# A change to a kernel

A Trainium2 kernel in Tile for eight cores. Each change is traced through the code before it is run; then its result is given, and at the end why.

## The inputs

From the reference program:

~~~python
D_MODEL = 1024
BATCH = 1
SEQ = 1024
DEPTH = 2
N_MIXERS = 2
HEAD_DIM = 64
ROPE_THETA = 500000.0
ROT_DIM = HEAD_DIM // 4
DIL_GROUPS = ((128, 1), (512, 4), (2048, 16))
DIL_HEADS = 4
N_DIL_HEADS = len(DIL_GROUPS) * DIL_HEADS
DIL_WIDTH = N_DIL_HEADS * HEAD_DIM
WIN_BLOCK = 64
MEM_LEN = 256
MEM_HEADS = 4
MEM_WIDTH = MEM_HEADS * HEAD_DIM
MLA_HEADS = 8
MLA_NOPE = 64
MLA_ROPE = 32
MLA_V = 64
Q_LORA = 256
KV_LORA = 128
MLA_Q_BLOCK = 128
N_GROUPS = 4
EXPERTS_PER_GROUP = 8
N_EXPERTS = N_GROUPS * EXPERTS_PER_GROUP
TOP_K = 2
D_EXPERT = 512
MOE_BLOCK = 128
LN_EPS = 1e-5
RMS_EPS = 1e-6
NEG_INF = -1e30
ALPHA = (2 * DEPTH) ** 0.25
BETA = (8 * DEPTH) ** -0.25
N_A_LAYERS = (DEPTH + 1) // 2
N_B_LAYERS = DEPTH // 2
A_IN_WIDTH = 3 * DIL_WIDTH + MEM_WIDTH
B_IN_WIDTH = Q_LORA + KV_LORA + MLA_ROPE + MEM_WIDTH
A_OUT_IN = DIL_HEADS * HEAD_DIM + MEM_WIDTH
B_OUT_IN = MLA_HEADS * MLA_V + MEM_WIDTH
kernel_name = "hybrid_dilated_mla_hmoe_encoder"
def setup_float32(seed: int = 0) -> dict:
    key = jax.random.key(0)
    ks = iter(jax.random.split(key, 32))
    def nrm(shape, scale):
        return jax.random.normal(next(ks), shape, jnp.float32) * scale
    D = D_MODEL
    return {
        "x": nrm((BATCH, SEQ, D), 1.0),
        "mem": nrm((BATCH, MEM_LEN, D), 1.0),
        "a_w_in": nrm((N_A_LAYERS, D, A_IN_WIDTH), D ** -0.5),
        "a_w_out": nrm((N_A_LAYERS, A_OUT_IN, D), A_OUT_IN ** -0.5 * BETA),
        "b_w_in": nrm((N_B_LAYERS, D, B_IN_WIDTH), D ** -0.5),
        "b_q_norm": 1.0 + nrm((N_B_LAYERS, Q_LORA), 0.02),
        "b_w_qb": nrm((N_B_LAYERS, Q_LORA, MLA_HEADS * (MLA_NOPE + MLA_ROPE)), Q_LORA ** -0.5),
        "b_kv_norm": 1.0 + nrm((N_B_LAYERS, KV_LORA), 0.02),
        "b_w_kvb": nrm((N_B_LAYERS, KV_LORA, MLA_HEADS * (MLA_NOPE + MLA_V)), KV_LORA ** -0.5),
        "b_w_out": nrm((N_B_LAYERS, B_OUT_IN, D), B_OUT_IN ** -0.5 * BETA),
        "mem_w_kv": nrm((DEPTH, D, 2 * MEM_WIDTH), D ** -0.5),
        "ln_mix_g": 1.0 + nrm((DEPTH, D), 0.02),
        "ln_mix_b": nrm((DEPTH, D), 0.02),
        "ln_ffn_g": 1.0 + nrm((DEPTH, D), 0.02),
        "ln_ffn_b": nrm((DEPTH, D), 0.02),
        "router_w_grp": nrm((DEPTH, D, N_GROUPS), D ** -0.5),
        "router_b_grp": nrm((DEPTH, N_GROUPS), 0.01),
        "router_w_exp": nrm((DEPTH, D, N_EXPERTS), D ** -0.5),
        "router_b_exp": nrm((DEPTH, N_EXPERTS), 0.01),
        "exp_w_gate": nrm((DEPTH, N_EXPERTS, D, D_EXPERT), D ** -0.5),
        "exp_w_up": nrm((DEPTH, N_EXPERTS, D, D_EXPERT), D ** -0.5),
        "exp_w_down": nrm((DEPTH, N_EXPERTS, D_EXPERT, D), D_EXPERT ** -0.5 * BETA),
    }
def setup_float32(seed=0):
    import zlib
    import numpy as np
    out = dict(_drawn_inputs(seed))
    spreads = {}
    factors = {'b_q_norm': 8.0, 'b_kv_norm': 8.0, 'router_b_grp': 7.754, 'router_b_exp': 7.27}
    for name, (base, spread) in spreads.items():
        noise = np.random.default_rng([zlib.crc32(name.encode()), seed]).standard_normal(out[name].shape)
        drawn = base * np.exp(spread * noise) if base else spread * noise
        out[name] = __import__('jax').numpy.asarray(drawn.astype(out[name].dtype))
    for name, factor in factors.items():
        out[name] = (out[name] * factor).astype(out[name].dtype)
    return out
def setup_inputs():
    return {k: jnp.asarray(v).astype(jnp.bfloat16) for k, v in setup_float32(0).items()}
~~~

## The kernel

This version passes the check below. Parts that the changes do not touch are left out, as marked.

~~~python
import math
from contextlib import ExitStack
import numpy as np
import concourse.bass as bass
from concourse import mybir
BF = mybir.dt.bfloat16
HF = mybir.dt.float16
F32 = mybir.dt.float32
U32 = mybir.dt.uint32
I32 = mybir.dt.int32
AF = mybir.ActivationFunctionType
ALU = mybir.AluOpType
AX = mybir.AxisListType
NEG = -1e30
ALPHA = 4.0 ** 0.25
C = 16
POS = 256
G8 = [list(range(8))]
DBG = False
def input_shard_spec():
    return {}
def _consts():
# ... lines 23 to 59 left out
    c["iotac"] = POS + np.tile(np.arange(1, C + 1, dtype=np.float32), (128, 32))
    return c
def kernel(tc, ins, outs):
    with ExitStack() as es:
        _body(tc, ins, outs[0], es)
def _body(tc, ins, out, es):
    nc = tc.nc
    import ml_dtypes
    cst = {}
    for k, v in _consts().items():
        f = np.float32 if k in ("iota32", "ropek") else (np.float16 if k in ("ropeq", "ropeo", "triu", "iotac") else ml_dtypes.bfloat16)
        cst[k] = nc.inline_tensor(np.ascontiguousarray(v.astype(f)), name="cst_" + k)
    def dump(name, ap):
        if DBG:
            d = nc.dram_tensor("dbg_" + name, list(ap.shape), ap.dtype, kind="ExternalOutput")
            nc.sync.dma_start(out=d[:], in_=ap)
    per = es.enter_context(tc.sbuf_pool(name="per", bufs=1))
    wk = es.enter_context(tc.sbuf_pool(name="wk", bufs=2))
    wx = es.enter_context(tc.sbuf_pool(name="wx", bufs=3))
    ps = es.enter_context(tc.psum_pool(name="ps", bufs=2))
    def pa(shape, dt=F32, name="pa"):
        return ps.tile(shape, dt, tag="a", name=name)
    def pb(shape, dt=F32, name="pb"):
        return ps.tile(shape, dt, tag="b", name=name)
    def pbig(shape, dt=F32, name="pbig"):
        return ps.tile(shape, dt, tag="big", name=name)
    def P1(shape, dt=BF, name=None):
        return per.tile(shape, dt, name=name)
    flip = [0]
    def evac(out_, in_):
        flip[0] ^= 1
        if flip[0]:
            nc.vector.tensor_copy(out=out_, in_=in_)
        else:
            nc.scalar.activation(out=out_, in_=in_, func=AF.Copy)
    def mm(o, l, r, start, stop, sk=False):
        nc.tensor.matmul(o, lhsT=l, rhs=r, start=start, stop=stop, skip_group_check=sk)
    def after(ins_, other, sync=False):
        kind = mybir.DependencyClass.Sync if sync else mybir.DependencyClass.NoSync
        tc.add_manual_dep(ins_.ins, other.ins.name, mybir.DependencyInfo(kind, mybir.DependencyReason.DATA), reason="load order")
    chain = []
    def paced(out_, in_, first=None):
        d = nc.sync.dma_start(out=out_, in_=in_)
        if len(chain) > 1:
            after(d, chain[-2], True)
        if chain:
            after(d, chain[-1])
        chain.append(d)
        return d
    phA = ExitStack()
    pA = phA.enter_context(tc.sbuf_pool(name="pA", bufs=1))
    ident = P1([128, 128], name="ident")
    nc.scalar.dma_start(out=ident[:], in_=cst["ident"][:])
    phS = ExitStack()
    pS = phS.enter_context(tc.sbuf_pool(name="pS", bufs=1))
    wA = pS.tile([128, 8, 2560], BF, name="wA")
    wa = ins["a_w_in"][0].rearrange("(k p) f -> p k f", p=128)
    def ldw(eng, c0, c1, ka=0, kb=8):
        d = eng.dma_start(out=wA[:, ka:kb, c0:c1], in_=wa[:, ka:kb, c0:c1])
        if eng is nc.sync:
            after(d, xod)
    ldw(nc.scalar, 768, 1536, 0, 2)
    pid = nc.partition_id()
    h = pid // 2
    u = pid % 2
    x = ins["x"][0]
    xo = wk.tile([128, 1024], BF, tag="xres", name="xo")
    nc.sync.dma_start(out=xo[0:64], in_=x[bass.ds(pid * 64, 64), :])
    xod = nc.sync.dma_start(out=xo[64:128], in_=x[bass.ds(pid * 64 + 512, 64), :])
    ldw(nc.scalar, 768, 1536, 2, 5)
    ldw(nc.scalar, 768, 1536, 5, 8)
    identh = P1([128, 128], HF, name="identh")
    nc.vector.tensor_copy(out=identh[:], in_=ident[:])
    rot = P1([128, 128], name="rot")
    after(nc.sync.dma_start(out=rot[:], in_=cst["rot"][:]), xod)
    ropa = pS.tile([128, 2, 128], HF, name="ropa")
    nc.gpsimd.memset(ropa[:, 0, :], 1.0)
    nc.gpsimd.memset(ropa[:, 1, :], 0.0)
    for b in (0, 64):
        nc.sync.dma_start(out=ropa[b:b + 16, :, :], in_=cst["ropeo"][bass.ds(pid, 1)].rearrange("o p c f -> p (o c) f"))
    ldw(nc.sync, 2048, 2560)
    ldw(nc.sync, 0, 768, 0, 4)
    ldw(nc.sync, 0, 768, 4, 8)
    ldw(nc.sync, 1536, 2048, 0, 4)
    ldw(nc.sync, 1536, 2048, 4, 8)
    memin = pA.tile([128, 2, 1024], BF, name="memin")
    nc.sync.dma_start(out=memin[:], in_=ins["mem"][0].rearrange("(a p) d -> p a d", p=128))
    wm0 = pA.tile([128, 8, 2, 64], BF, name="wm0")
    wm = ins["mem_w_kv"][0].rearrange("(k p) f -> p k f", p=128)
    nc.sync.dma_start(out=wm0[:, :, 0, :], in_=wm[:, :, bass.ds(h * 64, 64)])
    nc.sync.dma_start(out=wm0[:, :, 1, :], in_=wm[:, :, bass.ds(h * 64 + 256, 64)])
    masks = pA.tile([128, 4, 256], BF, name="masks")
    nc.sync.dma_start(out=masks[:], in_=cst["masks"][bass.ds(u, 1)].rearrange("o p (m f) -> p (o m) f", m=4))
    wm1 = []
    for i in range(2):
        t = pA.tile([128, 4, 512], BF, name="wm1_%d" % i)
        nc.sync.dma_start(out=t[:], in_=ins["mem_w_kv"][1].rearrange("(k p) f -> p k f", p=128)[:, 4 * i:4 * i + 4, :])
        wm1.append(t)
    triu = P1([128, 128], HF, name="triu")
    nc.sync.dma_start(out=triu[:], in_=cst["triu"][:])
    iota32 = P1([128, 32], F32, name="iota32")
    nc.sync.dma_start(out=iota32[:], in_=cst["iota32"][:])
    iotac = P1([128, 32, C], HF, name="iotac")
    nc.sync.dma_start(out=iotac[:], in_=cst["iotac"][:].rearrange("p (e j) -> p e j", j=C))
    iotau = P1([128, 32], U32, name="iotau")
    nc.vector.tensor_copy(out=iotau[:], in_=iota32[:])
    ones = P1([128, 128], name="ones")
    nc.vector.memset(ones[:], 1.0)
    mhalf = P1([128, 1], F32, name="mhalf")
    nc.gpsimd.memset(mhalf[:], -0.5)
    lnp = {}
    wr = {}
    br = {}
    def load_layer(l):
        for nm in ("ln_mix_g", "ln_mix_b", "ln_ffn_g", "ln_ffn_b"):
            t = wk.tile([128, 1024], BF, tag=nm, name=nm, bufs=1)
            nc.sync.dma_start(out=t[:], in_=ins[nm][l:l + 1, :].broadcast_to([128, 1024]))
            lnp[nm, l] = t
        t = wk.tile([128, 8, 40], BF, tag="wr", name="wr")
        nc.gpsimd.memset(t[:, :, 4:8], 0.0)
        nc.sync.dma_start(out=t[:, :, 0:4], in_=ins["router_w_grp"][l].rearrange("(k p) f -> p k f", p=128))
        nc.sync.dma_start(out=t[:, :, 8:40], in_=ins["router_w_exp"][l].rearrange("(k p) f -> p k f", p=128))
        wr[l] = t
        t = wk.tile([1, 40], BF, tag="br", name="br")
        nc.gpsimd.memset(t[:, 4:8], NEG)
        nc.sync.dma_start(out=t[:, 0:4], in_=ins["router_b_grp"][l:l + 1, :])
        nc.sync.dma_start(out=t[:, 8:40], in_=ins["router_b_exp"][l:l + 1, :])
        br[l] = t
    load_layer(0)
    wE = {}
    pX = [None]
    def load_experts(l, es_, gate=None):
        for e in es_:
            pool = wx if e < 3 else pX[0]
            a = pool.tile([128, 8, 512], BF, tag="wg", name="wg")
            b = pool.tile([128, 8, 512], BF, tag="wu", name="wu")
            d = pool.tile([128, 4, 1024], BF, tag="wd", name="wd")
            for t, nm in ((a, "exp_w_gate"), (b, "exp_w_up"), (d, "exp_w_down")):
                n = t.shape[1] // 2
                src = ins[nm][l, bass.ds(pid * 4 + e, 1)].rearrange("o (k p) f -> p (o k) f", p=128)
                if gate is not None:
                    nc.vector.tensor_copy(out=t[0:1, 0, 0:1], in_=gate)
                    gate = None
                for i in range(2):
                    paced(t[:, n * i:n * i + n], src[:, n * i:n * i + n])
            wE[l, e] = (a, b, d)
    def xpose8(src, dst, dt=BF):
        p = pa([128, 8, 128], dt, "tp")
        for k in range(8):
            nc.tensor.transpose(p[:, k, :], src[:, 128 * k:128 * k + 128], (ident if dt == BF else identh)[:])
        evac(dst[:, 0:4], p[:, 0:4])
        evac(dst[:, 4:8], p[:, 4:8])
    def exchange(outs_, parts, pat, repeat=False):
        with tc.collective(replica_groups=G8, shared_outs=outs_, sems=len(outs_)) as cc:
            incs = []
            for sem, o, part in zip(cc.sems, outs_, parts):
                kw = {"repeat": pat} if repeat else {"rearrange": pat}
                incs.append(cc.remote_dma_broadcast_einops(o, part(), remote_sem=sem, **kw))
            for sem, o, inc in zip(cc.sems, outs_, incs):
                cc.wait_inc(sem, inc, acquire=[o])
    def a2a(o, i, pat, repeat=False):
        exchange([o], [lambda: i], pat, repeat)
    A2A = "R p S f -> S p R f"
    xaT = pS.tile([128, 8, 128], BF, name="xaT")
    xpose8(xo[:], xaT[:])
    skv = pS.tile([128, 4, 2, 2, 128], HF, name="skv")
    sq = pS.tile([128, 4, 2, 2, 64], HF, name="sq")
    sv = pS.tile([128, 4, 2, 128], HF, name="sv")
    qz = pA.tile([128, 4, 512], HF, name="qz")
    nc.gpsimd.memset(qz[:], 0.0)
    def proj(c0, c1):
        p = pb([128, 4, 128], F32, "proj")
        for hh in range(4):
            for k in range(8):
                for i, c in enumerate((c0, c1)):
                    mm(p[64 * i:64 * i + 64, hh, :], wA[:, k, c + 64 * hh:c + 64 * hh + 64], xaT[:, k, :], k == 0, k == 7, True)
        return p
    def halves(ap):
        return ap.rearrange("p h (w i) -> p h w i", w=2)
    def rope(p, dst, rows):
        raw = pS.tile([128, 4, 128], HF, tag="ropr", name="ropr", bufs=2)
        nc.scalar.activation(out=raw[0:rows], in_=p[0:rows], func=AF.Copy)
        if rows < 128:
            nc.scalar.activation(out=dst[rows:128], in_=halves(p[rows:128]), func=AF.Copy)
        r = pb([128, 4, 128], F32, "rot")
        mm(r[0:rows], rot[0:rows, 0:rows], raw[0:rows], True, True)
        t = pS.tile([128, 4, 128], HF, tag="ropt", name="ropt", bufs=2)
        nc.vector.tensor_tensor(out=t[0:rows], in0=r[0:rows], in1=ropa[0:rows, 1, :].unsqueeze(1).to_broadcast([rows, 4, 128]), op=ALU.mult)
        nc.vector.tensor_tensor(out=raw[0:rows], in0=raw[0:rows], in1=ropa[0:rows, 0, :].unsqueeze(1).to_broadcast([rows, 4, 128]), op=ALU.mult)
        nc.vector.tensor_tensor(out=dst[0:rows], in0=halves(raw[0:rows]), in1=halves(t[0:rows]), op=ALU.add)
    rk = pA.tile([128, 8, 2, 128], HF, name="rk")
    rq = pA.tile([128, 8, 2, 64], HF, name="rq")
    rv = pA.tile([128, 8, 128], HF, name="rv")
    def make_k():
        for t, (c0, c1) in enumerate(((768, 1024), (1280, 2048))):
            p = proj(c0, c1)
            d = halves(skv[:, :, 0, t, :])
            rope(p[:], d, 128 if t == 0 else 64)
            for w in range(2):
                nc.vector.tensor_copy(out=skv[:, :, 1, t, 64 * w:64 * w + 64], in_=d[:, :, 1 - w, :])
        return skv[:].rearrange("p h u t f -> p (h u) (t f)")
    def make_q():
        for t, (c0, c1) in enumerate(((0, 256), (512, 2304))):
            p = proj(c0, c1)
            rope(p[:], sq[:, :, :, t, :], 128 if t == 0 else 64)
        return sq[:].rearrange("p h w t f -> p (h w) (t f)")
    def make_v():
        p = proj(1536, 1792)
        nc.scalar.activation(out=sv[:, :, 0, :], in_=p[:], func=AF.Copy)
        for w in range(2):
            nc.vector.tensor_copy(out=sv[:, :, 1, 64 * w:64 * w + 64], in_=p[:, :, 64 - 64 * w:128 - 64 * w])
        return sv[:].rearrange("p h u f -> p (h u) f")
    exchange([rk[:].rearrange("p r t f -> p r (t f)"), rq[:].rearrange("p r t f -> p r (t f)"), rv[:]], [make_k, make_q, make_v], A2A)
    phS.close()
    pV = phA.enter_context(tc.sbuf_pool(name="pV", bufs=1))
    awo = pV.tile([128, 4, 1024], BF, name="awo")
    nc.sync.dma_start(out=awo[0:64], in_=ins["a_w_out"][0, 0:256, :].rearrange("(h p) d -> p h d", p=64))
    nc.sync.dma_start(out=awo[64:128], in_=ins["a_w_out"][0, 256:512, :].rearrange("(h p) d -> p h d", p=64))
    load_experts(0, [0, 1, 2])
    vm = pA.tile([128, 2, 128], HF, name="vm")
    nc.gpsimd.memset(vm[:, :, 0:64], 1.0)
    kmT = pA.tile([128, 256], HF, name="kmT")
    nc.gpsimd.memset(kmT[0:64, :], 0.0)
    memT = pA.tile([128, 8, 256], BF, name="memT")
    for a in range(2):
        xpose8(memin[:, a, :], memT[:, :, 128 * a:128 * a + 128])
    p = pb([128, 256], F32, "pkm")
    for k in range(8):
        mm(p[64:128, :], wm0[:, k, 0, :], memT[:, k, :], k == 0, k == 7)
    evac(kmT[64:128, :], p[64:128, :])
    p = pb([128, 2, 64], F32, "pvm")
    for a in range(2):
        for k in range(8):
            mm(p[:, a, :], memT[:, k, 128 * a:128 * a + 128], wm0[:, k, 1, :], k == 0, k == 7)
    evac(vm[:, :, 64:128], p[:])
    km1 = P1([128, 2, 256], HF, name="km1")
    p = pb([128, 2, 256], F32, "pk1")
    for t in range(2):
        for k in range(8):
            mm(p[:, t, :], wm1[k // 4][:, k % 4, 128 * t:128 * t + 128], memT[:, k, :], k == 0, k == 7)
    evac(km1[:], p[:])
    vm1 = P1([128, 2, 256], HF, name="vm1")
    p = pb([128, 2, 256], F32, "pv1")
    for t in range(2):
        for k in range(8):
            mm(p[:, t, :], memT[:, k, 128 * t:128 * t + 128], wm1[k // 4][:, k % 4, 256:512], k == 0, k == 7)
    evac(vm1[:], p[:])
    kT = pA.tile([128, 2, 1088], HF, name="kT")
    for t in range(2):
        evac(kT[:, t, 64:1088].rearrange("p (w r i) -> p r w i", w=2, r=8), rk[:, :, t, :].rearrange("p r (w i) -> p r w i", w=2))
    nc.vector.tensor_copy(out=kT[:, 0, 0:64], in_=kT[:, 0, 1024:1088])
    for g in range(4):
        b = 64 * (g % 2)
        evac(qz[b:b + 64, g, :].rearrange("p (r i) -> p r i", r=8), rq[b:b + 64, :, g // 2, :])
    vT = pA.tile([128, 1088], HF, name="vT")
    evac(vT[:, 64:1088].rearrange("p (w r i) -> p r w i", w=2, r=8), rv[:].rearrange("p r (w i) -> p r w i", w=2))
    nc.vector.tensor_copy(out=vT[:, 0:64], in_=vT[:, 1024:1088])
    nm = pV.tile([128, 4, 4], BF, name="nm")
# ... lines 318 to 320 left out
    def mk(j):
        return masks[:, 0 if j == 0 else (2 if j == 3 else 1), :]
# ... lines 323 to 345 left out
    v0 = pV.tile([128, 5, 128], HF, name="v0")
    v1 = pV.tile([128, 8, 128], HF, name="v1")
    v2 = pV.tile([128, 8, 128], HF, name="v2")
# ... lines 349 to 364 left out
    nMz = pV.tile([128, 512], BF, name="nMz")
    nc.gpsimd.memset(nMz[:], 0.0)
    ones0 = pV.tile([128, 128], BF, name="ones0")
    nc.gpsimd.memset(ones0[:], 0.0)
    nc.gpsimd.memset(ones0[0:1], 1.0)
    zero = pV.tile([128, 128], BF, name="zero")
    nc.gpsimd.memset(zero[:], 0.0)
    rowt = pV.tile([1, 512], F32, name="rowt")
# ... lines 373 to 388 left out
    pm = pV.tile([128, 2, 512], HF, name="pm")
# ... lines 390 to 395 left out
    snd = pV.tile([128, 8, 64], HF, name="snd")
# ... lines 397 to 400 left out
    rec = pV.tile([128, 512], F32, name="rec")
    nc.vector.reciprocal(out=rec[0:64], in_=am[0:64])
    nc.vector.scalar_tensor_tensor(out=sndv[64:128], in0=am[64:128], scalar=1.0 / ALPHA, in1=rec[0:64], op0=ALU.mult, op1=ALU.mult)
    p0 = pV.tile([128, 4, 2, 128], HF, name="p0")
# ... lines 405 to 412 left out
    p1 = pV.tile([128, 4, 2, 128], HF, name="p1")
# ... lines 414 to 421 left out
    p2 = pV.tile([128, 8, 2, 32], HF, name="p2")
# ... lines 423 to 442 left out
    dr = pV.tile([128, 512], F32, name="dr")
    nc.scalar.activation(out=dr[64:65], in_=ac[64:65], func=AF.Copy)
    one = pV.tile([128, 1], F32, name="one")
    nc.gpsimd.memset(one[:], 1.0)
    dc = pa([128, 4], F32, "dc")
    for j in range(4):
        mm(dc[:, j:j + 1], dr[64:65, 128 * j:128 * j + 128], one[64:65], True, True)
    rc = pV.tile([128, 4], F32, name="rc")
    nc.vector.reciprocal(out=rc[:], in_=dc[:])
    rch = pV.tile([128, 4], HF, name="rch")
    nc.vector.tensor_scalar(out=rch[:], in0=rc[:], scalar1=1.0 / ALPHA, scalar2=None, op0=ALU.mult)
    rb = pb([128, 512], F32, "rb")
    for j in range(4):
        mm(rb[0:64, 128 * j:128 * j + 128], rch[:, j:j + 1].to_broadcast([128, 64]), identh[:], True, True)
    acs = pV.tile([64, 512], F32, name="acs")
    nc.scalar.activation(out=acs[:], in_=ac[0:64], func=AF.Copy)
    nc.vector.tensor_tensor(out=sndv[0:64], in0=rb[0:64], in1=acs[:], op=ALU.mult)
    dump("snd", snd[:])
    rcvA = P1([128, 8, 64], HF, name="rcvA")
    a2a(rcvA[:], snd[:], A2A)
    def resid(ypsum, x_):
        for b in range(2):
            mm(ypsum[:, b, :], (ident if x_.dtype == BF else identh)[:], x_[:, 512 * b:512 * b + 512], True, False)
    def layernorm(ypsum, l, which, odt=HF):
        g = lnp[f"ln_{which}_g", l]
        b = lnp[f"ln_{which}_b", l]
        s = wk.tile([128, 1024], F32, tag="lns", name="lns", bufs=1)
        st = wk.tile([128, 2, 6], F32, tag="lnst", name="lnst")
        for i in range(2):
            nc.vector.bn_stats(out=st[:, i, :], in_=ypsum[:, i, :])
        mv = wk.tile([128, 2], F32, tag="lnmv", name="lnmv")
        nc.vector.bn_aggr(out=mv[:], in_=st[:])
        rs = wk.tile([128, 1], F32, tag="lnrs", name="lnrs")
        ve = wk.tile([128, 1], F32, tag="lnve", name="lnve")
        nc.vector.tensor_scalar(out=ve[:], in0=mv[:, 1:2], scalar1=1e-5 / ALPHA ** 2, scalar2=None, op0=ALU.add)
        nc.gpsimd.tensor_tensor(out=rs[:], in0=ve[:], in1=mhalf[:], op=ALU.pow)
        xr = wk.tile([128, 1024], odt, tag="xres", name="xn")
        for i in range(2):
            c = slice(512 * i, 512 * i + 512)
            nc.vector.scalar_tensor_tensor(out=s[:, c], in0=ypsum[:, i, :], scalar=mv[:, 0:1], in1=g[:, c], op0=ALU.subtract, op1=ALU.mult)
        u = wk.tile([128, 512], HF, tag="lnu", name="lnu", bufs=1)
        nc.scalar.activation(out=u[:], in_=s[:, 512:1024], func=AF.Copy, scale=rs[:, 0:1])
        nc.vector.scalar_tensor_tensor(out=xr[:, 0:512], in0=s[:, 0:512], scalar=rs[:, 0:1], in1=b[:, 0:512], op0=ALU.mult, op1=ALU.add)
        nc.vector.tensor_tensor(out=xr[:, 512:1024], in0=u[:], in1=b[:, 512:1024], op=ALU.add)
        return xr
    def small(shape, dt, name):
        return wk.tile(shape, dt, tag=name, name=name, bufs=1)
    gate = [None]
    late = []
    def moe(xb, l, hook=None):
        with tc.sbuf_pool(name="pM", bufs=1) as pM:
            return moe_(xb, l, pM, hook)
    def moe_(xb, l, pM, hook):
        xoT = small([128, 8, 128], HF, "xoT")
        xpose8(xb[:], xoT[:], HF)
        pl = pb([128, 40], F32, "pl")
        for k in range(8):
            mm(pl[:], xoT[:, k, :], wr[l][:, k, :], k == 0, False)
        mm(pl[:], ones[0:1, :], br[l][:], False, True)
        g8 = small([128, 8], F32, "g8")
        gi = small([128, 8], U32, "gi")
        nc.vector.max_with_indices(out_max=g8[:], out_indices=gi[:], in_=pl[:, 0:8])
        gne = small([128, 4], F32, "gne")
        nc.vector.tensor_tensor(out=gne[:], in0=iotau[:, 0:4], in1=gi[:, 0:1].to_broadcast([128, 4]), op=ALU.not_equal)
        t32 = small([128, 4, 8], F32, "t32")
        nc.vector.scalar_tensor_tensor(out=t32[:], in0=gne[:].unsqueeze(2).to_broadcast([128, 4, 8]), scalar=NEG, in1=pl[:, 8:40].rearrange("p (g e) -> p g e", e=8), op0=ALU.mult, op1=ALU.add)
        e8 = small([128, 8], F32, "e8")
        ei = small([128, 8], U32, "ei")
        nc.vector.max_with_indices(out_max=e8[:], out_indices=ei[:], in_=t32[:].rearrange("p g e -> p (g e)"))
        m0 = small([128, 32], F32, "m0")
        nc.vector.tensor_tensor(out=m0[:], in0=iotau[:], in1=ei[:, 0:1].to_broadcast([128, 32]), op=ALU.is_equal)
        m1 = small([128, 32], F32, "m1")
        nc.vector.tensor_tensor(out=m1[:], in0=iotau[:], in1=ei[:, 1:2].to_broadcast([128, 32]), op=ALU.is_equal)
        M = small([128, 32], BF, "M")
        nc.vector.tensor_tensor(out=M[:], in0=m0[:], in1=m1[:], op=ALU.add)
        pp = pb([128, 2, 32], F32, "pp")
        mm(pp[:, 0, :], triu[:], M[:], True, True)
        mm(pp[:, 1, :], ones[:], M[:], True, True)
        Pm = small([128, 32, C], HF, "Pm")
        Pe = Pm[:].rearrange("p (s e) j -> p s (e j)", e=4)
        for q in range(2):
            nc.vector.tensor_tensor(
                out=Pm[:].rearrange("p (s e) j -> p s e j", e=4)[:, :, 2 * q:2 * q + 2, :],
                in0=iotac[:].rearrange("p (s e) j -> p s e j", e=4)[:, :, 2 * q:2 * q + 2, :],
                in1=pp[:, 0, :].rearrange("p (s e) -> p s e", e=4)[:, :, 2 * q:2 * q + 2].unsqueeze(3).to_broadcast([128, 8, 2, C]), op=ALU.is_equal)
        ng = small([128, 1], F32, "ng")
        gex = small([128, 4], F32, "gex")
        gs = small([128, 1], F32, "gs")
        NE = 4 * C
        dsnd = pM.tile([128, 2, 8, 8, 2 * C], HF, tag="xs", name="dsnd")
        drcv = pM.tile([128, 2, 8, 8, 2 * C], HF, tag="drcv", name="drcv")
        def dispatch(q):
            for kk in range(4):
                d = (pa if kk % 2 else pb)([128, 2, 8, 2 * C], F32, "disp")
                for i in range(2):
                    k = 2 * kk + i
                    mm(d[:, i], xb[:, 128 * k:128 * k + 128], Pe[:, :, 2 * C * q:2 * C * q + 2 * C], True, True)
                evac(dsnd[:, q, :, 2 * kk:2 * kk + 2, :].rearrange("p s i f -> p i s f"), d[:])
            return dsnd[:, q].rearrange("p s k f -> p s (k f)")
        exchange([drcv[:, q].rearrange("p r k f -> p r (k f)") for q in range(2)], [lambda: dispatch(0), lambda: dispatch(1)], A2A)
        cnt = small([128, 32], F32, "cnt")
        nc.vector.tensor_copy(out=cnt[:], in_=pp[:, 1, :])
# ... lines 545 to 556 left out
        nr = nc.values_load(rg[0:1, 0:1], min_val=0, max_val=16)
# ... lines 558 to 577 left out
        WT = small([128, 4, 128], HF, "WT")
# ... lines 579 to 582 left out
        fw = [pM.tile([128, 8, 512], BF, tag="fg", name="fg"), pM.tile([128, 8, 512], BF, tag="fu", name="fu"), pM.tile([128, 4, 1024], BF, tag="fd", name="fd")]
        def load_over(eng, fx):
            for t in fw:
                nc.gpsimd.tensor_copy(out=t[0:1, 0, 0:1], in_=drcv[0:1, 1, 7, 7, 0:1])
            for t, nm in zip(fw, ("exp_w_gate", "exp_w_up", "exp_w_down")):
                eng.dma_start(out=t[:], in_=ins[nm][l, bass.ds(fx, 1)].rearrange("o (k p) f -> p (o k) f", p=128))
        def ffn_over():
            fs = small([128, 32], F32, "fs")
            fv = small([128, 1], F32, "fv")
            nc.vector.tensor_scalar(out=fs[:], in0=iota32[:], scalar1=cx[:, 0:1], scalar2=None, op0=ALU.is_equal)
            nc.vector.tensor_tensor(out=fs[:], in0=fs[:], in1=og[:], op=ALU.mult)
            nc.vector.tensor_reduce(out=fv[:], in_=fs[:], axis=AX.X, op=ALU.add)
            hl = small([128, 4, 128], HF, "hl")
            for fp in range(2):
                pg_ = (pa if fp % 2 else pb)([128, 2, 2, 128], F32, "guo")
                for i in range(2):
                    f = 2 * fp + i
                    for w in range(2):
                        for k in range(8):
                            mm(pg_[:, w, i], fw[w][:, k, 128 * f:128 * f + 128], xoT[:, k, :], k == 0, k == 7)
                sg = wk.tile([128, 2, 128], HF, tag="sg", name="sg")
                nc.scalar.activation(out=sg[:], in_=pg_[:, 0], func=AF.Silu)
                nc.vector.tensor_tensor(out=hl[:, 2 * fp:2 * fp + 2, :], in0=pg_[:, 1], in1=sg[:], op=ALU.mult)
            py = pbig([128, 2, 512], F32, "pyo")
            for b in range(2):
                for f in range(4):
                    mm(py[:, b, :], hl[:, f, :], fw[2][:, f, 512 * b:512 * b + 512], f == 0, f == 3)
                xs = xb[:, 512 * b:512 * b + 512]
                nc.vector.scalar_tensor_tensor(out=xs, in0=py[:, b, :], scalar=fv[:, 0:1], in1=xs, op0=ALU.mult, op1=ALU.add)
# ... lines 612 to 616 left out
        ysnd = pM.tile([128, 4, 1024], HF, tag="xs", name="ysnd")
        yrcv = pM.tile([128, 4, 1024], HF, tag="yrcv", name="yrcv")
        def expert(e):
            wg, wu, wd = wE[l, e]
            hT = wx.tile([128, 4, C, 8], HF, tag="hT", name="hT", bufs=2)
            for fp in range(2):
# ... lines 623 to 628 left out
                sg = wk.tile([128, 2, 8, C], HF, tag="sg", name="sg")
                nc.scalar.activation(out=sg[:], in_=pg_[:, 0], func=AF.Silu)
                for i in range(2):
                    nc.vector.tensor_tensor(out=hT[:, 2 * fp + i].rearrange("p j r -> p r j"), in0=pg_[:, 1, i], in1=sg[:, i], op=ALU.mult)
            py = pbig([128, 2, 512], F32, "py")
            for b in range(2):
                for f in range(4):
                    mm(py[:, b, :], hT[:, f, :, :].rearrange("p j r -> p (j r)"), wd[:, f, 512 * b:512 * b + 512], f == 0, f == 3)
                evac(ysnd[:, e, 512 * b:512 * b + 512], py[:, b, :])
        def pair(t):
            expert(2 * t)
            expert(2 * t + 1)
            return ysnd[:, 2 * t:2 * t + 2]
        exchange([yrcv[:, 0:2], yrcv[:, 2:4]], [lambda: pair(0), lambda: pair(1)], "R (q S) t d -> S (R q) t d")
        if l == 0:
            gt = per.tile([1, 1], BF, name="gt")
            late.append(nc.vector.tensor_copy(out=gt[:], in_=yrcv[0:1, 3, 0:1]))
            gate[0] = gt[:]
        with tc.If(nr > 0):
            ffn_over()
            with tc.If(nr > 1):
                with tc.For_i(1, nr, 1):
                    nc.vector.tensor_scalar(out=over[:], in0=iota32[:], scalar1=cx[:, 0:1], scalar2=None, op0=ALU.not_equal)
                    nc.vector.tensor_tensor(out=cnt[:], in0=cnt[:], in1=over[:], op=ALU.mult)
                    nc.vector.max_with_indices(out_max=c8[:], out_indices=ci[:], in_=cnt[:])
                    nc.vector.tensor_copy(out=cx[:], in_=ci[:, 0:1])
                    nc.vector.tensor_copy(out=rg[:, 1:2], in_=ci[0:1, 0:1])
                    fy = nc.values_load(rg[0:1, 1:2], engines=[mybir.EngineType.SP], min_val=0, max_val=31)
                    load_over(nc.sync, fy)
                    ffn_over()
        po = pbig([128, 2, 512], F32, "po")
        resid(po, xb)
        for t in range(4):
            for b in range(2):
                mm(po[:, b, :], WT[:, t, :], yrcv[:, t, 512 * b:512 * b + 512], False, t == 3)
        return po
    py = pbig([128, 2, 512], F32, "pya")
    resid(py, xo)
    for b in range(2):
        for hh in range(4):
            mm(py[:, b, :], rcvA[:, 2 * hh:2 * hh + 2, :].rearrange("p u f -> p (u f)"), awo[:, hh, 512 * b:512 * b + 512], False, hh == 3)
    phA.close()
    pX[0] = es.enter_context(tc.sbuf_pool(name="pX", bufs=1))
    load_experts(0, [3])
    pW = es.enter_context(tc.sbuf_pool(name="pW", bufs=1))
    bwi = pW.tile([128, 8, 672], BF, name="bwi")
    bwo = pW.tile([128, 4, 1024], BF, name="bwo")
    bwm = pW.tile([128, 2, 1024], BF, name="bwm")
    wqb = pW.tile([128, 2, 128], HF, name="wqb")
    wqr = pW.tile([128, 2, 96], BF, name="wqr")
    wkv = pW.tile([128, 128], HF, name="wkv")
    wkr = pW.tile([128, 128], BF, name="wkr")
    nrm = pW.tile([128, 3], BF, name="nrm")
    nrmf = pW.tile([128, 3], F32, name="nrmf")
    ropq = pW.tile([128, 1024], HF, name="ropq")
    ropk = pW.tile([128, 32], F32, name="ropk")
# ... lines 685 to 700 left out
    after(nc.vector.tensor_copy(out=nrmf[:], in_=nrm[:]), late[0])
# ... lines 702 to 718 left out
    ags = pB.tile([128, 4, 128], HF, name="ags")
    nc.gpsimd.memset(ags[:, 3, :], 0.0)
    sqj = pB.tile([128, 256], BF, name="sqj")
    ssq = pB.tile([128, 2], F32, name="ssq")
    nc.scalar.activation(out=sqj[:], in_=pj[:, 0, 0:256], func=AF.Square, accum_out=ssq[:, 0:1])
    nc.scalar.activation(out=sqj[:, 0:128], in_=pj[:, 0, 256:384], func=AF.Square, accum_out=ssq[:, 1:2])
    rr = pB.tile([128, 2], F32, name="rr")
    nc.vector.tensor_scalar(out=rr[:, 0:1], in0=ssq[:, 0:1], scalar1=1.0 / 256, scalar2=1e-6, op0=ALU.mult, op1=ALU.add)
    nc.vector.tensor_scalar(out=rr[:, 1:2], in0=ssq[:, 1:2], scalar1=1.0 / 128, scalar2=1e-6, op0=ALU.mult, op1=ALU.add)
    ri = pB.tile([128, 2], F32, name="ri")
    nc.gpsimd.tensor_tensor(out=ri[:], in0=rr[:], in1=mhalf[:].to_broadcast([128, 2]), op=ALU.pow)
    cn = pB.tile([128, 416], HF, name="cn")
    nc.vector.tensor_scalar(out=cn[:, 0:256], in0=pj[:, 0, 0:256], scalar1=ri[:, 0:1], scalar2=None, op0=ALU.mult)
    nc.scalar.activation(out=cn[:, 256:384], in_=pj[:, 0, 256:384], func=AF.Copy, scale=ri[:, 1:2])
    kt_ = pB.tile([128, 4, 16], F32, name="kt_")
# ... lines 734 to 745 left out
    nc.vector.tensor_copy(out=ags[:, 0:3, :], in_=tp[:, 0:3, :])
    nc.scalar.activation(out=ags[0:32, 3, :], in_=tp[0:32, 3, :], func=AF.Copy)
    agr = pB.tile([128, 8, 4, 128], HF, name="agr")
    a2a(agr[:].rearrange("p r k f -> p r (k f)"), ags[:].rearrange("p k f -> p (k f)"), "R p f -> S p R f", repeat=True)
# ... lines 750 to 752 left out
    qmb = pB.tile([128, 256], HF, name="qmb")
    nc.scalar.activation(out=qmb[:], in_=pj[:, 1, 0:256], func=AF.Copy)
    tp = pa([128, 8, 128], HF, "tpq")
    for k in range(2):
        nc.tensor.transpose(tp[:, k, :], qmb[:, 128 * k:128 * k + 128], identh[:])
    qmT = pB.tile([128, 2, 128], HF, name="qmT")
    nc.vector.tensor_copy(out=qmT[:], in_=tp[:, 0:2, :])
    sm = pbig([128, 4, 256], F32, "smb")
    for hh in range(4):
        b = 64 * (hh % 2)
        mm(sm[:, 2 * (hh % 2) + hh // 2, :], qmT[b:b + 64, hh // 2, :], km1[b:b + 64, hh // 2, :], True, True)
    nmx = pB.tile([128, 4], F32, name="nmx")
    nc.vector.tensor_reduce(out=nmx[:], in_=sm[:], axis=AX.X, op=ALU.max, negate=True)
    nc.vector.tensor_scalar(out=nmx[:], in0=nmx[:], scalar1=0.125, scalar2=None, op0=ALU.mult)
    pmb = pB.tile([128, 4, 256], HF, name="pmb")
    den = pB.tile([128, 4], F32, name="den")
    for hh in range(4):
        nc.scalar.activation(out=pmb[:, hh, :], in_=sm[:, hh, :], func=AF.Exp, scale=0.125, bias=nmx[:, hh:hh + 1], accum_out=den[:, hh:hh + 1])
    kTb = pB.tile([128, 1024], HF, name="kTb")
    qTb = pB.tile([128, 1024], HF, name="qTb")
    nc.gpsimd.memset(kTb[96:128, :], 0.0)
    nc.gpsimd.memset(qTb[96:128, :], 0.0)
    nc.gpsimd.memset(kTb[96:97, :], 64.0)
    nc.vector.tensor_copy(out=kTb[64:96, :].rearrange("p (r f) -> p r f", r=8), in_=agr[0:32, :, 3, :])
    tmp = pB.tile([128, 1024], F32, name="tmpq")
    for c in range(2):
        cs = slice(512 * c, 512 * c + 512)
        p = pb([128, 512], F32, "pq")
        for k in range(2):
            mm(p[:], wqb[:, k, :], agr[:, 4 * c:4 * c + 4, k, :], k == 0, k == 1)
        nc.scalar.activation(out=qTb[0:64, cs], in_=p[0:64], func=AF.Copy)
        nc.vector.tensor_tensor(out=tmp[64:128, cs], in0=p[64:128], in1=ropq[64:128, cs], op=ALU.mult)
        nc.vector.tensor_tensor(out=qTb[64:96, cs], in0=tmp[64:96, cs], in1=tmp[96:128, cs], op=ALU.add)
        p = pb([128, 512], F32, "pkk")
        mm(p[0:64], wkv[:, 0:64], agr[:, 4 * c:4 * c + 4, 2, :], True, True)
        nc.scalar.activation(out=kTb[0:64, cs], in_=p[0:64], func=AF.Copy)
    vb = pB.tile([128, 8, 65], HF, name="vb")
    nc.gpsimd.memset(vb[:, :, 64:65], 1.0)
    p = pb([128, 8, 64], F32, "pvb")
    for r in range(8):
        mm(p[:, r, :], agr[:, r, 2, :], wkv[:, 64:128], True, True)
    nc.scalar.activation(out=vb[:, :, 0:64], in_=p[:], func=AF.Copy)
    zeroh = pB.tile([128, 128], HF, name="zeroh")
    nc.gpsimd.memset(zeroh[:], 0.0)
    nmb = pB.tile([128, 8], BF, name="nmb")
    def qmax(qb):
        s = pbig([128, 2, 512], F32, "sb")
        for c in range(2):
            mm(s[:, c, :], qTb[:, 128 * qb:128 * qb + 128], kTb[:, 512 * c:512 * c + 512], True, True)
        nc.vector.tensor_reduce(out=nmb[:, qb:qb + 1], in_=s[:].rearrange("p b f -> p (b f)"), axis=AX.X, op=ALU.max, negate=True)
        if qb % 4 == 3:
            c = qb // 4
            rw = pa([128, 512], F32, "rw")
            for j in range(4):
                mm(rw[96:97, 128 * j:128 * j + 128], nmb[:, 4 * c + j:4 * c + j + 1], ident[:], True, True)
            nc.scalar.activation(out=qTb[96:97, 512 * c:512 * c + 512], in_=rw[96:97, :], func=AF.Copy, scale=1.0 / 64)
    oS = pB.tile([128, 8, 64], HF, name="oS")
    pTb = pB.tile([128, 2, 8, 512], HF, name="pTb")
    recb = pB.tile([128, 2, 4], F32, name="recb")
    def probs(c, r, acc):
        s = pa([128, 512], F32, "s2b")
        mm(s[:], kTb[:, 128 * r:128 * r + 128], qTb[:, 512 * c:512 * c + 512], True, True)
        nc.scalar.activation(out=pTb[:, c, r, :], in_=s[:], func=AF.Exp, scale=96 ** -0.5)
        for j in range(4):
            mm(acc[:, j, :], pTb[:, c, r, 128 * j:128 * j + 128], vb[:, r, :], False, r == 7 and j == 3, True)
    def norm(c, acc):
        nc.vector.reciprocal(out=recb[:, c, :], in_=acc[:, :, 64])
        nc.vector.scalar_tensor_tensor(out=oS[:, 4 * c:4 * c + 4, :], in0=acc[:, :, 0:64], scalar=1.0 / ALPHA, in1=recb[:, c, :].unsqueeze(2).to_broadcast([128, 4, 64]), op0=ALU.mult, op1=ALU.mult)
# ... lines 821 to 823 left out
    for hh in range(4):
# ... lines 825 to 828 left out
    pmT = pB.tile([128, 8, 128], HF, name="pmT")
    nc.vector.tensor_copy(out=pmT[:], in_=tp[:])
    mo = pb([128, 2, 128], F32, "mo")
    for hh in range(4):
        b = 64 * (hh % 2)
        for t in range(2):
            mm(mo[b:b + 64, hh // 2, :], vm1[:, t, 64 * hh:64 * hh + 64], pmT[:, 4 * (hh % 2) + 2 * (hh // 2) + t, :], t == 0, t == 1, True)
    moT = pB.tile([128, 2, 128], HF, name="moT")
    nc.vector.tensor_copy(out=moT[:], in_=mo[:])
    acc = pb([128, 4, 65], F32, "acc0")
    mm(acc[:].rearrange("p j f -> p (j f)"), zeroh[:], vb[:, 0:4, :].rearrange("p j f -> p (j f)"), True, False, True)
    for r in range(8):
# ... lines 841 to 843 left out
    norm(0, acc)
    acc = pb([128, 4, 65], F32, "acc1")
    mm(acc[:].rearrange("p j f -> p (j f)"), zeroh[:], vb[:, 0:4, :].rearrange("p j f -> p (j f)"), True, False, True)
    for r in range(0, 8, 2):
        s = pbig([128, 2, 512], F32, "s2c")
        for i in range(2):
            mm(s[:, i, :], kTb[:, 128 * (r + i):128 * (r + i) + 128], qTb[:, 512:1024], True, True)
        nc.scalar.activation(out=pTb[:, 1, r:r + 2, :], in_=s[:], func=AF.Exp, scale=96 ** -0.5)
        for i in range(2):
            for j in range(4):
                mm(acc[:, j, :], pTb[:, 1, r + i, 128 * j:128 * j + 128], vb[:, r + i, :], False, r + i == 7 and j == 3, True)
    norm(1, acc)
    rcvB = pB.tile([128, 8, 64], HF, name="rcvB")
    a2a(rcvB[:], oS[:], A2A)
    rcvB2 = pB.tile([128, 4, 128], HF, name="rcvB2")
    tp = pa([128, 8, 128], HF, "tpo")
    for t in range(4):
        nc.tensor.transpose(tp[:, t, :], rcvB[:, 2 * t:2 * t + 2, :].rearrange("p a f -> p (a f)"), identh[:])
    evac(rcvB2[:, 0:2], tp[:, 0:2, :])
    evac(rcvB2[:, 2:4], tp[:, 2:4, :])
    py = pbig([128, 2, 512], F32, "pyb")
    resid(py, x2)
    for b in range(2):
        bs = slice(512 * b, 512 * b + 512)
        for t in range(2):
            mm(py[:, b, :], moT[:, t, :], bwm[:, t, bs], False, False)
        for hh in range(4):
            mm(py[:, b, :], rcvB2[:, hh, :], bwo[:, hh, bs], False, hh == 3)
    phB.close()
    x3 = layernorm(py, 1, "mix")
# ... lines 874 to 877 left out
    fin = pF.tile([128, 2, 8, 512], BF, name="fin")
# ... lines 879 to 883 left out
~~~

## The check

Each version is built for the chip and then run in the instruction-level simulator with its race detector on. The run must end, and the outputs must be finite and agree with the reference within bounds. A version can fail by a data race, a semaphore race, a deadlock, NaN or inf, wrong values, a read of memory that it has not written, or a refusal by the build. The simulator fills memory that was never written with NaN and refuses most reads of bytes that still belong to an earlier tile. Tile gives a tile its slot at its first write; tiles of one tag take their slots in the order in which the code first writes them, while other ready work may be reordered; a deadlock over slots is found when the kernel is built. The race detector takes semaphore waits and drains, with what follows from them, as order. Queue order serves between TensorE's matmuls and transposes, except in the row-tile case below; on another engine it does not order a compute instruction's write after an earlier compute instruction's read, whatever the distance. It also counts as data races, when nothing orders them, two engines on one PSUM bank and 32-partition quadrant, reads included; two matmuls from different row tiles of one tiling mode into one bank and quadrant; and two Pool instructions in which different Q7 cores both read or both write the same 16 partitions, the cores being counted from each operand's start partition. A wait on an engine's compute instruction covers its earlier compute instructions. Most reads of SBUF or PSUM bytes last written under another tensor's name are refused, padding included.

## Change 1, to the kernel above

~~~diff
--- before.py
+++ after.py
@@ -92,11 +92,22 @@
             nc.vector.tensor_copy(out=out_, in_=in_)
         else:
             nc.scalar.activation(out=out_, in_=in_, func=AF.Copy)
+    last = [None]
     def mm(o, l, r, start, stop, sk=False):
-        nc.tensor.matmul(o, lhsT=l, rhs=r, start=start, stop=stop, skip_group_check=sk)
+        last[0] = nc.tensor.matmul(o, lhsT=l, rhs=r, start=start, stop=stop, skip_group_check=sk)
     def after(ins_, other, sync=False):
         kind = mybir.DependencyClass.Sync if sync else mybir.DependencyClass.NoSync
         tc.add_manual_dep(ins_.ins, other.ins.name, mybir.DependencyInfo(kind, mybir.DependencyReason.DATA), reason="load order")
+    def warm(n, dep=None):
+        p = pa([128, 512], F32, "warm")
+        for i in range(n):
+            prev = last[0]
+            mm(p[:], ones[:, 0:128], ones[:], True, True)
+            if prev is not None:
+                after(last[0], prev)
+            if dep is not None:
+                after(last[0], dep, True)
+                dep = None
     chain = []
     def paced(out_, in_, first=None):
         d = nc.sync.dma_start(out=out_, in_=in_)
@@ -108,6 +119,8 @@
         return d
     phA = ExitStack()
     pA = phA.enter_context(tc.sbuf_pool(name="pA", bufs=1))
+    ones = P1([128, 512], name="ones")
+    nc.vector.memset(ones[:], 1.0)
     ident = P1([128, 128], name="ident")
     nc.scalar.dma_start(out=ident[:], in_=cst["ident"][:])
     phS = ExitStack()
@@ -126,8 +139,9 @@
     xo = wk.tile([128, 1024], BF, tag="xres", name="xo")
     nc.sync.dma_start(out=xo[0:64], in_=x[bass.ds(pid * 64, 64), :])
     xod = nc.sync.dma_start(out=xo[64:128], in_=x[bass.ds(pid * 64 + 512, 64), :])
-    ldw(nc.scalar, 768, 1536, 2, 5)
-    ldw(nc.scalar, 768, 1536, 5, 8)
+    ldw(nc.sync, 768, 1536, 2, 5)
+    ldw(nc.sync, 768, 1536, 5, 8)
+    warm(16)
     identh = P1([128, 128], HF, name="identh")
     nc.vector.tensor_copy(out=identh[:], in_=ident[:])
     rot = P1([128, 128], name="rot")
@@ -143,49 +157,55 @@
     ldw(nc.sync, 1536, 2048, 0, 4)
     ldw(nc.sync, 1536, 2048, 4, 8)
     memin = pA.tile([128, 2, 1024], BF, name="memin")
-    nc.sync.dma_start(out=memin[:], in_=ins["mem"][0].rearrange("(a p) d -> p a d", p=128))
+    after(nc.sync.dma_start(out=memin[:], in_=ins["mem"][0].rearrange("(a p) d -> p a d", p=128)), xod)
     wm0 = pA.tile([128, 8, 2, 64], BF, name="wm0")
     wm = ins["mem_w_kv"][0].rearrange("(k p) f -> p k f", p=128)
     nc.sync.dma_start(out=wm0[:, :, 0, :], in_=wm[:, :, bass.ds(h * 64, 64)])
     nc.sync.dma_start(out=wm0[:, :, 1, :], in_=wm[:, :, bass.ds(h * 64 + 256, 64)])
     masks = pA.tile([128, 4, 256], BF, name="masks")
     nc.sync.dma_start(out=masks[:], in_=cst["masks"][bass.ds(u, 1)].rearrange("o p (m f) -> p (o m) f", m=4))
-    wm1 = []
-    for i in range(2):
-        t = pA.tile([128, 4, 512], BF, name="wm1_%d" % i)
-        nc.sync.dma_start(out=t[:], in_=ins["mem_w_kv"][1].rearrange("(k p) f -> p k f", p=128)[:, 4 * i:4 * i + 4, :])
-        wm1.append(t)
-    triu = P1([128, 128], HF, name="triu")
-    nc.sync.dma_start(out=triu[:], in_=cst["triu"][:])
-    iota32 = P1([128, 32], F32, name="iota32")
-    nc.sync.dma_start(out=iota32[:], in_=cst["iota32"][:])
-    iotac = P1([128, 32, C], HF, name="iotac")
-    nc.sync.dma_start(out=iotac[:], in_=cst["iotac"][:].rearrange("p (e j) -> p e j", j=C))
-    iotau = P1([128, 32], U32, name="iotau")
-    nc.vector.tensor_copy(out=iotau[:], in_=iota32[:])
-    ones = P1([128, 128], name="ones")
-    nc.vector.memset(ones[:], 1.0)
     mhalf = P1([128, 1], F32, name="mhalf")
     nc.gpsimd.memset(mhalf[:], -0.5)
+    triu = P1([128, 128], HF, name="triu")
+    iota32 = P1([128, 32], F32, name="iota32")
+    iotac = P1([128, 32, C], HF, name="iotac")
+    iotau = P1([128, 32], U32, name="iotau")
+    wm1 = [pA.tile([128, 4, 512], BF, name="wm1_%d" % i) for i in range(2)]
+    def load_more(dep):
+        prev = dep
+        def ld(o, i):
+            nonlocal prev
+            d = nc.sync.dma_start(out=o, in_=i)
+            after(d, prev, prev is dep)
+            prev = d
+        for i in range(2):
+            ld(wm1[i][:], ins["mem_w_kv"][1].rearrange("(k p) f -> p k f", p=128)[:, 4 * i:4 * i + 4, :])
+        ld(awo[0:64], ins["a_w_out"][0, 0:256, :].rearrange("(h p) d -> p h d", p=64))
+        ld(awo[64:128], ins["a_w_out"][0, 256:512, :].rearrange("(h p) d -> p h d", p=64))
+        load_layer(0, ld)
+        ld(triu[:], cst["triu"][:])
+        ld(iota32[:], cst["iota32"][:])
+        ld(iotac[:], cst["iotac"][:].rearrange("p (e j) -> p e j", j=C))
+        nc.gpsimd.tensor_copy(out=iotau[:], in_=iota32[:])
+        chain.append(prev)
     lnp = {}
     wr = {}
     br = {}
-    def load_layer(l):
+    def load_layer(l, ld=lambda o, i: nc.sync.dma_start(out=o, in_=i)):
         for nm in ("ln_mix_g", "ln_mix_b", "ln_ffn_g", "ln_ffn_b"):
             t = wk.tile([128, 1024], BF, tag=nm, name=nm, bufs=1)
-            nc.sync.dma_start(out=t[:], in_=ins[nm][l:l + 1, :].broadcast_to([128, 1024]))
+            ld(t[:], ins[nm][l:l + 1, :].broadcast_to([128, 1024]))
             lnp[nm, l] = t
         t = wk.tile([128, 8, 40], BF, tag="wr", name="wr")
         nc.gpsimd.memset(t[:, :, 4:8], 0.0)
-        nc.sync.dma_start(out=t[:, :, 0:4], in_=ins["router_w_grp"][l].rearrange("(k p) f -> p k f", p=128))
-        nc.sync.dma_start(out=t[:, :, 8:40], in_=ins["router_w_exp"][l].rearrange("(k p) f -> p k f", p=128))
+        ld(t[:, :, 0:4], ins["router_w_grp"][l].rearrange("(k p) f -> p k f", p=128))
+        ld(t[:, :, 8:40], ins["router_w_exp"][l].rearrange("(k p) f -> p k f", p=128))
         wr[l] = t
         t = wk.tile([1, 40], BF, tag="br", name="br")
         nc.gpsimd.memset(t[:, 4:8], NEG)
-        nc.sync.dma_start(out=t[:, 0:4], in_=ins["router_b_grp"][l:l + 1, :])
-        nc.sync.dma_start(out=t[:, 8:40], in_=ins["router_b_exp"][l:l + 1, :])
+        ld(t[:, 0:4], ins["router_b_grp"][l:l + 1, :])
+        ld(t[:, 8:40], ins["router_b_exp"][l:l + 1, :])
         br[l] = t
-    load_layer(0)
     wE = {}
     pX = [None]
     def load_experts(l, es_, gate=None):
@@ -263,18 +283,18 @@
             p = proj(c0, c1)
             rope(p[:], sq[:, :, :, t, :], 128 if t == 0 else 64)
         return sq[:].rearrange("p h w t f -> p (h w) (t f)")
+    vready = [None]
     def make_v():
         p = proj(1536, 1792)
         nc.scalar.activation(out=sv[:, :, 0, :], in_=p[:], func=AF.Copy)
         for w in range(2):
-            nc.vector.tensor_copy(out=sv[:, :, 1, 64 * w:64 * w + 64], in_=p[:, :, 64 - 64 * w:128 - 64 * w])
+            vready[0] = nc.vector.tensor_copy(out=sv[:, :, 1, 64 * w:64 * w + 64], in_=p[:, :, 64 - 64 * w:128 - 64 * w])
         return sv[:].rearrange("p h u f -> p (h u) f")
     exchange([rk[:].rearrange("p r t f -> p r (t f)"), rq[:].rearrange("p r t f -> p r (t f)"), rv[:]], [make_k, make_q, make_v], A2A)
     phS.close()
     pV = phA.enter_context(tc.sbuf_pool(name="pV", bufs=1))
     awo = pV.tile([128, 4, 1024], BF, name="awo")
-    nc.sync.dma_start(out=awo[0:64], in_=ins["a_w_out"][0, 0:256, :].rearrange("(h p) d -> p h d", p=64))
-    nc.sync.dma_start(out=awo[64:128], in_=ins["a_w_out"][0, 256:512, :].rearrange("(h p) d -> p h d", p=64))
+    load_more(vready[0])
     load_experts(0, [0, 1, 2])
     vm = pA.tile([128, 2, 128], HF, name="vm")
     nc.gpsimd.memset(vm[:, :, 0:64], 1.0)
@@ -292,18 +312,6 @@
         for k in range(8):
             mm(p[:, a, :], memT[:, k, 128 * a:128 * a + 128], wm0[:, k, 1, :], k == 0, k == 7)
     evac(vm[:, :, 64:128], p[:])
-    km1 = P1([128, 2, 256], HF, name="km1")
-    p = pb([128, 2, 256], F32, "pk1")
-    for t in range(2):
-        for k in range(8):
-            mm(p[:, t, :], wm1[k // 4][:, k % 4, 128 * t:128 * t + 128], memT[:, k, :], k == 0, k == 7)
-    evac(km1[:], p[:])
-    vm1 = P1([128, 2, 256], HF, name="vm1")
-    p = pb([128, 2, 256], F32, "pv1")
-    for t in range(2):
-        for k in range(8):
-            mm(p[:, t, :], memT[:, k, 128 * t:128 * t + 128], wm1[k // 4][:, k % 4, 256:512], k == 0, k == 7)
-    evac(vm1[:], p[:])
     kT = pA.tile([128, 2, 1088], HF, name="kT")
     for t in range(2):
         evac(kT[:, t, 64:1088].rearrange("p (w r i) -> p r w i", w=2, r=8), rk[:, :, t, :].rearrange("p r (w i) -> p r w i", w=2))
@@ -458,6 +466,18 @@
     nc.scalar.activation(out=acs[:], in_=ac[0:64], func=AF.Copy)
     nc.vector.tensor_tensor(out=sndv[0:64], in0=rb[0:64], in1=acs[:], op=ALU.mult)
     dump("snd", snd[:])
+    km1 = P1([128, 2, 256], HF, name="km1")
+    p = pb([128, 2, 256], F32, "pk1")
+    for t in range(2):
+        for k in range(8):
+            mm(p[:, t, :], wm1[k // 4][:, k % 4, 128 * t:128 * t + 128], memT[:, k, :], k == 0, k == 7)
+    evac(km1[:], p[:])
+    vm1 = P1([128, 2, 256], HF, name="vm1")
+    p = pb([128, 2, 256], F32, "pv1")
+    for t in range(2):
+        for k in range(8):
+            mm(p[:, t, :], memT[:, k, 128 * t:128 * t + 128], wm1[k // 4][:, k % 4, 256:512], k == 0, k == 7)
+    evac(vm1[:], p[:])
     rcvA = P1([128, 8, 64], HF, name="rcvA")
     a2a(rcvA[:], snd[:], A2A)
     def resid(ypsum, x_):
@@ -467,6 +487,8 @@
         g = lnp[f"ln_{which}_g", l]
         b = lnp[f"ln_{which}_b", l]
         s = wk.tile([128, 1024], F32, tag="lns", name="lns", bufs=1)
+        if odt == HF:
+            warm(6)
         st = wk.tile([128, 2, 6], F32, tag="lnst", name="lnst")
         for i in range(2):
             nc.vector.bn_stats(out=st[:, i, :], in_=ypsum[:, i, :])
@@ -479,7 +501,9 @@
         xr = wk.tile([128, 1024], odt, tag="xres", name="xn")
         for i in range(2):
             c = slice(512 * i, 512 * i + 512)
-            nc.vector.scalar_tensor_tensor(out=s[:, c], in0=ypsum[:, i, :], scalar=mv[:, 0:1], in1=g[:, c], op0=ALU.subtract, op1=ALU.mult)
+            mid = nc.vector.scalar_tensor_tensor(out=s[:, c], in0=ypsum[:, i, :], scalar=mv[:, 0:1], in1=g[:, c], op0=ALU.subtract, op1=ALU.mult)
+            if i == 0 and odt == HF:
+                warm(6, mid)
         u = wk.tile([128, 512], HF, tag="lnu", name="lnu", bufs=1)
         nc.scalar.activation(out=u[:], in_=s[:, 512:1024], func=AF.Copy, scale=rs[:, 0:1])
         nc.vector.scalar_tensor_tensor(out=xr[:, 0:512], in0=s[:, 0:512], scalar=rs[:, 0:1], in1=b[:, 0:512], op0=ALU.mult, op1=ALU.add)
@@ -498,7 +522,8 @@
         pl = pb([128, 40], F32, "pl")
         for k in range(8):
             mm(pl[:], xoT[:, k, :], wr[l][:, k, :], k == 0, False)
-        mm(pl[:], ones[0:1, :], br[l][:], False, True)
+        mm(pl[:], ones[0:1, 0:128], br[l][:], False, True)
+        warm(6)
         g8 = small([128, 8], F32, "g8")
         gi = small([128, 8], U32, "gi")
         nc.vector.max_with_indices(out_max=g8[:], out_indices=gi[:], in_=pl[:, 0:8])
@@ -517,7 +542,8 @@
         nc.vector.tensor_tensor(out=M[:], in0=m0[:], in1=m1[:], op=ALU.add)
         pp = pb([128, 2, 32], F32, "pp")
         mm(pp[:, 0, :], triu[:], M[:], True, True)
-        mm(pp[:, 1, :], ones[:], M[:], True, True)
+        mm(pp[:, 1, :], ones[:, 0:128], M[:], True, True)
+        warm(4)
         Pm = small([128, 32, C], HF, "Pm")
         Pe = Pm[:].rearrange("p (s e) j -> p s (e j)", e=4)
         for q in range(2):
@@ -644,7 +670,7 @@
             gt = per.tile([1, 1], BF, name="gt")
             late.append(nc.vector.tensor_copy(out=gt[:], in_=yrcv[0:1, 3, 0:1]))
             gate[0] = gt[:]
-        with tc.If(nr > 0):
+        with tc.If(nr > 0) as cmp:
             ffn_over()
             with tc.If(nr > 1):
                 with tc.For_i(1, nr, 1):
@@ -656,6 +682,9 @@
                     fy = nc.values_load(rg[0:1, 1:2], engines=[mybir.EngineType.SP], min_val=0, max_val=31)
                     load_over(nc.sync, fy)
                     ffn_over()
+        with cmp.Else():
+            last[0] = None
+            warm(7)
         po = pbig([128, 2, 512], F32, "po")
         resid(po, xb)
         for t in range(4):
@@ -767,7 +796,8 @@
     pmb = pB.tile([128, 4, 256], HF, name="pmb")
     den = pB.tile([128, 4], F32, name="den")
     for hh in range(4):
-        nc.scalar.activation(out=pmb[:, hh, :], in_=sm[:, hh, :], func=AF.Exp, scale=0.125, bias=nmx[:, hh:hh + 1], accum_out=den[:, hh:hh + 1])
+        pex = nc.scalar.activation(out=pmb[:, hh, :], in_=sm[:, hh, :], func=AF.Exp, scale=0.125, bias=nmx[:, hh:hh + 1], accum_out=den[:, hh:hh + 1])
+    warm(16, pex)
     kTb = pB.tile([128, 1024], HF, name="kTb")
     qTb = pB.tile([128, 1024], HF, name="qTb")
     nc.gpsimd.memset(kTb[96:128, :], 0.0)
@@ -853,6 +883,7 @@
             for j in range(4):
                 mm(acc[:, j, :], pTb[:, 1, r + i, 128 * j:128 * j + 128], vb[:, r + i, :], False, r + i == 7 and j == 3, True)
     norm(1, acc)
+    warm(8)
     rcvB = pB.tile([128, 8, 64], HF, name="rcvB")
     a2a(rcvB[:], oS[:], A2A)
     rcvB2 = pB.tile([128, 4, 128], HF, name="rcvB2")
~~~

### Trace

1. The hunks, in order.
 - `mm` stores its instruction in `last[0]`. `warm(n, dep)` takes one `pa` tile [128, 512] F32 and runs n matmuls of `ones` into it.
 - `ones` grows from [128,128] to [128,512] BF and moves to the top.
 - Two `ldw` calls move from scalar to sync, followed by `warm(16)`. `memin` gets an edge to `xod`.
 - The loads of `wm1`, `triu`, `iota32`, `iotac`, `awo` and layer 0 move into `load_more(dep)`. `iotau` is now written by Pool.
 - `load_layer` takes `ld`, and `make_v` records `vready`.
 - The `km1`/`vm1` blocks move behind `snd`.
 - Warms are added in `layernorm`, `moe_`, an `Else`, after `pmb`, and after `norm(1, acc)`.

2. PSUM room. The `warm` tile is 512 × 4 = 2048 bytes, one bank. Tag "a" already holds `xpose8`'s 8 × 128 × 2 = 2048 bytes, so its slot stays one bank. The sum is a: 2, b: 2, big: 2 × 2 = 4, which is 8 banks and unchanged.

3. Is the warm matmul legal? `mm(p[:], ones[:, 0:128], ones[:], True, True)` has 128 stationary columns, 512 moving, both bf16 in SBUF, fp32 out in one bank. Each matmul has start and stop, so each overwrites with 128.0; nothing reads `p`, and the value is finite. `nc.vector.memset(ones[:], 1.0)` stands above the first `warm`, so all bytes are written under that name.

4. Do the two old users fit the wider `ones`? `ones[0:1, 0:128]` gives K=1, M=128, and `ones[:, 0:128]` gives K=M=128; both were narrowed. Whether an omitted line uses `ones[:]` is not visible; the visible attention code has its own `ones0`.

5. Edges in `warm`, by hand for the first call. At i=0, `prev` is None and no edge is added; at i=1 there is an edge to matmul 0; at i=15 to matmul 14. In `warm(6, mid)`, i=0 has `prev` = the end of the first warm (NoSync, same engine) plus a Sync edge to the DVE instruction `mid`; then `dep = None`. All targets are earlier in the code.

6. Can a slot deadlock follow? A warm waits for a free slot of tag "a", so for accesses to earlier "a" tiles, and for earlier instructions only. Example: `warm(16, pex)` comes after `tpq`; `pex` needs `sm` (tag big) and `nmx`, which need `qmT` from `tpq`. None needs an "a" tile coming later. `rw` and `s2b` come later, and warm's release happens after its last matmul. No cycle forms.

7. The slot behind a warm has no reader to order its next writer, so what remains is between two TensorE writes. Queue order serves there unless the two are from different row tiles of one tiling mode. At the start: warm in slot 0, `xpose8(xo)` in slot 1, `xpose8(memin a=0)` in slot 0, a K=128 transpose. After the layernorm warms come the `xoT` transposes (K=128), then `disp` (K=128). After `warm(16, pex)` come `rw` (lhsT `nmb` on 128 partitions) and `s2b` (K=128). After `warm(8)` come `tpo` and later users. The single-row `dc` in tag "a" lies far from any warm among printed lines. Every visible successor uses the full 128 rows, as the warm does.

8. Bank conflicts with other engines: `mid` and `bn_stats` read `ypsum` in tag big, `pl` and `pp` are in tag b, and the warm writes tag a. Two live tiles never share a bank, and the slot's previous readers are awaited by Tile.

9. The `Else`: `with cmp.Else():` directly follows the outer If; the nested If belongs to `tc.If(nr > 1)` and closes inside it. `last[0] = None` removes an edge to a matmul inside the other branch. After the block, `resid(po, xb)` sets `last[0]` to an ordinary matmul before the next `warm`, so no edge points into a branch. Slot use in both branches ("guo" in If, "warm" in Else) is dependency work that Tile carries for conditional blocks.

10. `load_more(vready[0])` is called after `awo = pV.tile(...)` and after the exchange ran `make_v`, so both names are bound; `load_layer` and `chain` too. Trips: `wm1[0]` with `prev is dep` True takes a Sync edge on the DVE copy; `wm1[1]` takes a NoSync edge to the first; then `awo` twice, eight layer loads, and `triu`, `iota32`, `iotac` last. Then `chain` = [iotac]. The first `paced` adds an edge to chain[-1]; the second adds a Sync edge to iotac.

11. Does `awo` on the SP queue block something that it waits for? `awo` reuses bytes of pS, so it waits for the exchange's sends. Those need `wA`, `ropa` and `rot`, whose SP loads precede `vready` or feed the k and q parts. Could an SP load of `wA` 0:768 (the q part) fall behind `awo`? `vready` needs only columns 1536:1792, so by columns the Sync edge alone does not exclude it. However, all `ldw` loads stand earlier in the code and have no data to wait for except the core's own queue, while `awo` becomes ready only after pS is released, which depends on `make_q`'s reads of those loads. The scheduler therefore cannot place `awo` before them.

12. First readers of the moved data: `iotau`, `iota32`, `triu`, `iotac` and `wr` are first read in `moe_`, `lnp` in `layernorm`, `awo` at `pya`, `wm1` at `pk1`. All stand after `load_more`. `nc.gpsimd.tensor_copy(out=iotau[:], in_=iota32[:])` is SBUF to SBUF from partition 0, legal on Pool; each core serves its own 16 partitions.

13. The moved `km1`/`vm1`: `memT` and `wm1` are in pA, closed only by `phA.close()` after `pya`. `km1` and `vm1` are in `per` and read in the second layer. The two `evac` calls flip parity twice, so other evacuations keep their engines. `pk1`/`pv1` take tag b behind `rb`, whose only reader is the `sndv` product just above.

14. Space in the MoE phase, in bytes. wx 73728 + 2048; pX 24576; pW about 26688; pM 6 × 8192 = 49152; wk about 26400 with a 2-byte `xres`; per about 6432, including 768 of growth. Sum about 209000 against roughly 212992. The omitted small tiles and the last `odt` are not printed, so the total cannot be closed; the growth is 768 bytes.

15. The `ldw` loads on sync write column and k ranges of `wA` disjoint from their neighbours', with an edge to `xod`, which is already bound. `memin` is the same. Tile supplies the waits of `proj` on them.

16. Weighing. No printed line gives a certain fault. The riskiest new access is the `warm` write in the `Else`, closed by `last[0] = None` and the following `resid(po, xb)`. The second risk is the SBUF margin in step 14. The forecast is that the version runs to the end with unchanged values.

Verdict before the run: it passes the check (chance of passing: 80 in 100).

### Result

The version passed the check.

## Why change 1 passed

A near version deadlocked:

~~~text
concourse.bass_interp.DeadlockException: Deadlock detected!
Tile ln_ffn_g_1921 (needed by I-1922, InstDMACopy from kernel.py::194) is waiting for a slot of tag 'ln_ffn_g' (without tag= or offset=, a tile's tag is its name) of pool 'wk' (bufs=1); all of that tag's slots are held by ln_ffn_g_584.
Tile ln_ffn_b_1923 (needed by I-1924, InstDMACopy from kernel.py::194) is waiting for a slot of tag 'ln_ffn_b' (without tag= or offset=, a tile's tag is its name) of pool 'wk' (bufs=1); all of that tag's slots are held by ln_ffn_b_586.
If the tiles on a line above must be live at the same time, raise bufs= for their tag or give some of them another tag.
[cut]
~~~

From that version to this one:

~~~diff
--- before.py
+++ after.py
@@ -684,4 +684,5 @@
                     ffn_over()
         with cmp.Else():
+            last[0] = None
             warm(7)
         po = pbig([128, 2, 512], F32, "po")
~~~

The place most likely to break is the new arm `with cmp.Else():`. `warm` gives its first matmul an edge to whatever `last[0]` holds.

Python traces the If arm first, so without a reset `last[0]` there is the last matmul of `ffn_over` inside `tc.For_i(1, nr, 1)`: `mm(py[:, b, :], hl[:, f, :], ...)` at b=1, f=3. An instruction of one arm would then have to follow one inside the other arm's loop. `last[0] = None` makes `prev` None, so the first matmul in the arm gets no such edge; the other six chain inside the arm.

The near version differs only by that line, and its build deadlocked. The message names slots: the second `ln_ffn_g` and `ln_ffn_b` tiles wait because the first ones hold the only slot (`bufs=1`). Likely the Else block could not be scheduled, so `po` and the first layer's later layernorm, which reads the held tiles, were never placed and never released them. The message does not name the manual edge.

The deciding rule comes from the code together with the message: a manual edge may not lead from one arm into the other. The pages say only that an If block is scheduled as a discrete unit. The near version gives no program, so nothing reaches a chip.

The trace in hindsight. The forecast was right. Step 9 decided it: it names `last[0] = None` as what removes the edge into the other branch, and shows that `resid(po, xb)` replaces `last[0]` before the next `warm`.

One statement in step 12 is false: "`iotau`, `iota32`, ... are first read in `moe_`". The first read of `iota32` is the Pool copy into `iotau` inside `load_more`, after its load; order still holds.

Step 11 is also false where it says that `vready` needs only columns 1536:1792. `proj(1536, 1792)` takes four heads of 64 columns from each of its two starts, so it reads columns 1536:2048. Going by columns alone, the conclusion stands, since 0:768 is still not among them.

Step 7 calls `dc` far from any warm, which the printed lines do not bear out: they show no tag "a" tile between `dc` and the `phA.close()` that ends the first mixer, and the next printed users of the tag are the warms in `layernorm`. What orders that slot is the reader of `dc`, the `reciprocal` into `rc`.

Step 14 recounts to 209024 bytes from its own parts against roughly 212992, and it rests on left-out tiles. Step 7 speaks only of printed users of tag "a". The pass settles both doubts for the build and the detector.

To carry over. When a helper chains each instruction to the last one through a Python variable, check what that variable holds at the start of an Else arm: it must not still name an instruction traced in the If arm.
